# Stick-breaking attention: computing the softplus log terms on ScalarE straight from the PSUM scores

A Trainium2 kernel in raw Bass, reviewed for correctness before it was run.

## The reference

~~~python
import jax, jax.numpy as jnp
from jax import lax
import numpy as np
D_MODEL = 1024
BATCH = 1
SEQ = 256
DEPTH = 2
MEM_LEN = 256
HEAD_DIM = 64
N_SELF_HEADS = 12
N_KV_HEADS_SWA = 3
N_CROSS_HEADS = 4
SWA_WINDOW = 128
BLOCK = 128
ROPE_THETA = 10000.0
D_FF = 3584
N_EXPERTS = 8
TOP_K = 2
RMS_EPS = 1e-6
N_MIXERS = 2
MAX_START = 4096
SELF_W = N_SELF_HEADS * HEAD_DIM
KV_W_SWA = N_KV_HEADS_SWA * HEAD_DIM
CROSS_W = N_CROSS_HEADS * HEAD_DIM
IN_W_SWA = SELF_W + 2 * KV_W_SWA + CROSS_W
IN_W_SB = 3 * SELF_W + CROSS_W
MIX_W = SELF_W + CROSS_W
kernel_name = "hybrid_swa_stickbreak_memx_moe"
def rms_norm(x, g):
    xf = x.astype(jnp.float32)
    var = jnp.mean(xf * xf, axis=-1, keepdims=True)
    return (xf * lax.rsqrt(var + RMS_EPS) * g.astype(jnp.float32)).astype(x.dtype)
def rope(x, positions):
    inv_freq = ROPE_THETA ** (-jnp.arange(0, HEAD_DIM, 2, dtype=jnp.float32) / HEAD_DIM)
    ang = positions.astype(jnp.float32)[..., None] * inv_freq
    cos = jnp.cos(ang)[:, :, None, :]
    sin = jnp.sin(ang)[:, :, None, :]
    xf = x.astype(jnp.float32)
    x1, x2 = jnp.split(xf, 2, axis=-1)
    out = jnp.concatenate([x1 * cos - x2 * sin, x2 * cos + x1 * sin], axis=-1)
    return out.astype(x.dtype)
def swa_sink_attention(q, k, v, sinks):
    B, S, Hq, hd = q.shape
    Hkv = k.shape[2]
    G = Hq // Hkv
    nb = S // BLOCK
    scale = hd ** -0.5
    qb = q.reshape(B, nb, BLOCK, Hkv, G, hd)
    def band(t):
        tb = t.reshape(B, nb, BLOCK, Hkv, hd)
        prev = jnp.pad(tb[:, :-1], ((0, 0), (1, 0), (0, 0), (0, 0), (0, 0)))
        return jnp.concatenate([prev, tb], axis=2)
    kband, vband = band(k), band(v)
    scores = jnp.einsum('bnqhgd,bnkhd->bnhgqk', qb, kband,
                        preferred_element_type=jnp.float32) * scale
    qi = jnp.arange(BLOCK)[:, None]
    kj = jnp.arange(2 * BLOCK)[None, :]
    diff = qi + BLOCK - kj
    in_win = (diff >= 0) & (diff < SWA_WINDOW)
    blk = jnp.arange(nb)[:, None]
    key_ok = (blk * BLOCK + kj - BLOCK) >= 0
    mask = in_win[None, :, :] & key_ok[:, None, :]
    scores = jnp.where(mask[None, :, None, None], scores, -jnp.inf)
    sink = sinks.astype(jnp.float32).reshape(Hkv, G)[None, None, :, :, None, None]
    m = jnp.maximum(jnp.max(scores, axis=-1, keepdims=True), sink)
    p = jnp.exp(scores - m)
    denom = jnp.sum(p, axis=-1, keepdims=True) + jnp.exp(sink - m)
    probs = (p / denom).astype(v.dtype)
    out = jnp.einsum('bnhgqk,bnkhd->bnqhgd', probs, vband)
    return out.reshape(B, S, Hq * hd)
def stick_breaking_attention(q, k, v):
    B, S, H, hd = q.shape
    nb = S // BLOCK
    scale = hd ** -0.5
    qb = q.reshape(B, nb, BLOCK, H, hd).transpose(1, 0, 3, 2, 4)
    kt = k.transpose(0, 2, 1, 3)
    vt = v.transpose(0, 2, 1, 3)
    s_idx = jnp.arange(S)
    def one_block(args):
        q_blk, blk = args
        z = jnp.einsum('bhqd,bhkd->bhqk', q_blk, kt,
                       preferred_element_type=jnp.float32) * scale
        t_idx = blk * BLOCK + jnp.arange(BLOCK)
        causal = s_idx[None, :] < t_idx[:, None]
        log_1m = jnp.where(causal, jax.nn.log_sigmoid(-z), 0.0)
        later = lax.cumsum(log_1m, axis=3, reverse=True) - log_1m
        w = jnp.where(causal, jnp.exp(jax.nn.log_sigmoid(z) + later), 0.0)
        return jnp.einsum('bhqk,bhkd->bhqd', w.astype(vt.dtype), vt)
    out = lax.map(one_block, (qb, jnp.arange(nb)))
    return out.transpose(1, 0, 3, 2, 4).reshape(B, S, H * hd)
def memory_cross_attention(qc, mem_n, w_mem_kv):
    B, S, _ = qc.shape
    kv = mem_n @ w_mem_kv
    km, vm = jnp.split(kv, 2, axis=-1)
    qh = qc.reshape(B, S, N_CROSS_HEADS, HEAD_DIM)
    km = km.reshape(B, MEM_LEN, N_CROSS_HEADS, HEAD_DIM)
    vm = vm.reshape(B, MEM_LEN, N_CROSS_HEADS, HEAD_DIM)
    scores = jnp.einsum('bshd,bmhd->bhsm', qh, km,
                        preferred_element_type=jnp.float32) * (HEAD_DIM ** -0.5)
    probs = jax.nn.softmax(scores, axis=-1).astype(vm.dtype)
    out = jnp.einsum('bhsm,bmhd->bshd', probs, vm)
    return out.reshape(B, S, CROSS_W)
def token_mixing(h, mem, positions, mixer, p):
    B, S, _ = h.shape
    xn = rms_norm(h, p['attn_pre_g'])
    proj = xn @ p['w_in']
    if mixer == 0:
        q, k, v, qc = jnp.split(proj, [SELF_W, SELF_W + KV_W_SWA, SELF_W + 2 * KV_W_SWA], axis=-1)
        q = rope(q.reshape(B, S, N_SELF_HEADS, HEAD_DIM), positions)
        k = rope(k.reshape(B, S, N_KV_HEADS_SWA, HEAD_DIM), positions)
        v = v.reshape(B, S, N_KV_HEADS_SWA, HEAD_DIM)
        self_out = swa_sink_attention(q, k, v, p['sinks'])
    else:
        q, k, v, qc = jnp.split(proj, [SELF_W, 2 * SELF_W, 3 * SELF_W], axis=-1)
        q = q.reshape(B, S, N_SELF_HEADS, HEAD_DIM)
        k = k.reshape(B, S, N_SELF_HEADS, HEAD_DIM)
        v = v.reshape(B, S, N_SELF_HEADS, HEAD_DIM)
        self_out = stick_breaking_attention(q, k, v)
    mem_n = rms_norm(mem, p['mem_g'])
    cross_out = memory_cross_attention(qc, mem_n, p['w_mem_kv'])
    mixed = jnp.concatenate([self_out, cross_out], axis=-1) @ p['w_out']
    return h + rms_norm(mixed, p['attn_post_g'])
def swiglu(x, w_gate, w_up, w_down):
    return (jax.nn.silu(x @ w_gate) * (x @ w_up)) @ w_down
def moe_swiglu(x, w_router, w_gate, w_up, w_down):
    B, S, D = x.shape
    xt = x.reshape(B * S, D)
    logits = jnp.matmul(xt, w_router, preferred_element_type=jnp.float32)
    top_vals, top_idx = lax.top_k(logits, TOP_K)
    top_w = jax.nn.softmax(top_vals, axis=-1)
    gates = jnp.sum(jax.nn.one_hot(top_idx, N_EXPERTS, dtype=jnp.float32) * top_w[..., None], axis=1)
    out = jnp.zeros((B * S, D), jnp.float32)
    for e in range(N_EXPERTS):
        y = swiglu(xt, w_gate[e], w_up[e], w_down[e]).astype(jnp.float32)
        out = out + gates[:, e:e + 1] * y
    return out.astype(x.dtype).reshape(B, S, D)
def channel_mixing(h, layer_idx, p):
    xn = rms_norm(h, p['ffn_pre_g'])
    if layer_idx % 2 == 0:
        y = swiglu(xn, p['w_gate'], p['w_up'], p['w_down'])
    else:
        y = moe_swiglu(xn, p['w_router'], p['w_gate'], p['w_up'], p['w_down'])
    return h + rms_norm(y, p['ffn_post_g'])
def setup_inputs(seed: int = 0) -> dict:
    key = jax.random.key(seed)
    ks = jax.random.split(key, 32)
    f32 = jnp.float32
    def nrm(k, shape, fan_in):
        return jax.random.normal(k, shape, f32) * (fan_in ** -0.5)
    def gain(k):
        return 1.0 + 0.05 * jax.random.normal(k, (D_MODEL,), f32)
    x = jax.random.normal(ks[0], (BATCH, SEQ, D_MODEL), f32)
    mem = jax.random.normal(ks[1], (BATCH, MEM_LEN, D_MODEL), f32)
    start = jax.random.randint(ks[2], (BATCH, 1), 0, MAX_START, dtype=jnp.int32)
    positions = start + jnp.arange(SEQ, dtype=jnp.int32)[None, :]
    return {
        "x": x,
        "mem": mem,
        "positions": positions,
        "l0_attn_pre_g": gain(ks[3]),
        "l0_mem_g": gain(ks[4]),
        "l0_w_in": nrm(ks[5], (D_MODEL, IN_W_SWA), D_MODEL),
        "l0_w_mem_kv": nrm(ks[6], (D_MODEL, 2 * CROSS_W), D_MODEL),
        "l0_sinks": 0.5 * jax.random.normal(ks[7], (N_SELF_HEADS,), f32),
        "l0_w_out": nrm(ks[8], (MIX_W, D_MODEL), MIX_W),
        "l0_attn_post_g": gain(ks[9]),
        "l0_ffn_pre_g": gain(ks[10]),
        "l0_w_gate": nrm(ks[11], (D_MODEL, D_FF), D_MODEL),
        "l0_w_up": nrm(ks[12], (D_MODEL, D_FF), D_MODEL),
        "l0_w_down": nrm(ks[13], (D_FF, D_MODEL), D_FF),
        "l0_ffn_post_g": gain(ks[14]),
        "l1_attn_pre_g": gain(ks[15]),
        "l1_mem_g": gain(ks[16]),
        "l1_w_in": nrm(ks[17], (D_MODEL, IN_W_SB), D_MODEL),
        "l1_w_mem_kv": nrm(ks[18], (D_MODEL, 2 * CROSS_W), D_MODEL),
        "l1_w_out": nrm(ks[19], (MIX_W, D_MODEL), MIX_W),
        "l1_attn_post_g": gain(ks[20]),
        "l1_ffn_pre_g": gain(ks[21]),
        "l1_w_router": nrm(ks[22], (D_MODEL, N_EXPERTS), D_MODEL),
        "l1_w_gate": nrm(ks[23], (N_EXPERTS, D_MODEL, D_FF), D_MODEL),
        "l1_w_up": nrm(ks[24], (N_EXPERTS, D_MODEL, D_FF), D_MODEL),
        "l1_w_down": nrm(ks[25], (N_EXPERTS, D_FF, D_MODEL), D_FF),
        "l1_ffn_post_g": gain(ks[26]),
    }
def reference(x, mem, positions,
              l0_attn_pre_g, l0_mem_g, l0_w_in, l0_w_mem_kv, l0_sinks, l0_w_out, l0_attn_post_g,
              l0_ffn_pre_g, l0_w_gate, l0_w_up, l0_w_down, l0_ffn_post_g,
              l1_attn_pre_g, l1_mem_g, l1_w_in, l1_w_mem_kv, l1_w_out, l1_attn_post_g,
              l1_ffn_pre_g, l1_w_router, l1_w_gate, l1_w_up, l1_w_down, l1_ffn_post_g):
    layers = [
        dict(attn_pre_g=l0_attn_pre_g, mem_g=l0_mem_g, w_in=l0_w_in, w_mem_kv=l0_w_mem_kv,
             sinks=l0_sinks, w_out=l0_w_out, attn_post_g=l0_attn_post_g,
             ffn_pre_g=l0_ffn_pre_g, w_gate=l0_w_gate, w_up=l0_w_up, w_down=l0_w_down,
             ffn_post_g=l0_ffn_post_g),
        dict(attn_pre_g=l1_attn_pre_g, mem_g=l1_mem_g, w_in=l1_w_in, w_mem_kv=l1_w_mem_kv,
             w_out=l1_w_out, attn_post_g=l1_attn_post_g,
             ffn_pre_g=l1_ffn_pre_g, w_router=l1_w_router, w_gate=l1_w_gate, w_up=l1_w_up,
             w_down=l1_w_down, ffn_post_g=l1_ffn_post_g),
    ]
    h = x
    for i in range(DEPTH):
        p = layers[i]
        h = token_mixing(h, mem, positions, i % N_MIXERS, p)
        h = channel_mixing(h, i, p)
    return h
_drawn_inputs = setup_inputs
def setup_inputs(seed=0):
    import zlib
    import numpy as np
    out = dict(_drawn_inputs(seed))
    spreads = {}
    factors = {'l1_mem_g': 8.0}
    for name, (base, spread) in spreads.items():
        noise = np.random.default_rng([zlib.crc32(name.encode()), seed]).standard_normal(out[name].shape)
        drawn = base * np.exp(spread * noise) if base else spread * noise
        out[name] = __import__('jax').numpy.asarray(drawn.astype(out[name].dtype))
    for name, factor in factors.items():
        out[name] = (out[name] * factor).astype(out[name].dtype)
    return out
~~~

## The kernel before

This version passed the check below.

Parts that the change does not touch are left out, as marked.

~~~python
from contextlib import ExitStack
import concourse.bass as bass
from concourse import mybir
P = 128
D = 1024
KD = D // P
S = 256
NT = S // P
HD = 64
NH = 12
NKV = 3
NC = 4
GQ = NH // NKV
MEM = 256
FF = 3584
FB = 512
NB = FF // FB
CB = FB // P
NE = 8
CAP = P
MAX_JOBS = NE + NE // 2 - 1
EPS = 1e-6
SCALE = HD ** -0.5
THETA = 10000.0
PW = KD * FB // 2
RAW = 6
CUT = 3
NPC = 6 * NB
NEG = -1.0e30
BIG = 3.0e38
TWO_PI = 6.283185307179586
# ... lines 32 to 34 left out
ROUND = 12582912.0
ALU = mybir.AluOpType
ACT = mybir.ActivationFunctionType
AX = mybir.AxisListType
# ... lines 39 to 43 left out
NORMS = ["l0_mem_g", "l0_attn_pre_g", "l0_attn_post_g", "l0_ffn_pre_g", "l1_mem_g", "l0_ffn_post_g",
         "l1_attn_pre_g", "l1_attn_post_g", "l1_ffn_pre_g", "l1_ffn_post_g"]
MEM0, PRE0, POST0, FPRE0, MEM1, FPOST0, PRE1, POST1, FPRE1, FPOST1 = range(len(NORMS))
NORM_ORDER = [(MEM0, 0), (MEM0, 1), (PRE0, 0), (PRE0, 1), (POST0, 0), (FPRE0, 0), (POST0, 1), (FPRE0, 1),
              (MEM1, 0), (MEM1, 1), (FPOST0, 0), (PRE1, 0), (FPOST0, 1), (PRE1, 1),
              (POST1, 0), (FPRE1, 0), (POST1, 1), (FPRE1, 1), (FPOST1, 0), (FPOST1, 1)]
NORM_COUNT = {x: n + 1 for n, x in enumerate(NORM_ORDER)}
NG = 2
TURN = (1, 1, 4, 4, 5, 5, 2, 8)
USED_TURN = 27
class Banks:
# ... lines 55 to 58 left out
    def fill(self, label, bank, j=0):
        n = self.count[bank]
        self.count[bank] += 1
        self.at[label] = (bank, n + 1)
        return self.drained[bank], n + j * TURN[bank]
    def full(self, label, j=0):
        bank, n = self.at[label]
        return self.filled[bank], n + j * TURN[bank]
    def empty(self, label, j=0):
        bank, n = self.at[label]
        return self.drained[bank], n + j * TURN[bank]
    def full_sem(self, label):
        return self.filled[self.at[label][0]]
    def empty_sem(self, label):
        return self.drained[self.at[label][0]]
def trunk(nc, t):
    with ExitStack() as ctx:
        def sb(name, shape, dt=F32):
            return ctx.enter_context(nc.sbuf_tensor(name, shape, dt))
        def sem(name):
            return ctx.enter_context(nc.semaphore(name))
# ... lines 80 to 115 left out
        NU = 2 * (NKV + 1) * NT
# ... lines 117 to 128 left out
        chosen_b = sb("chosen_b", [P, NT, NE], BF16)
        ones_b = sb("ones_b", [P, P], BF16)
        before_b = sb("before_b", [P, P], BF16)
        gates = sb("gates", [P, NT, NE])
        rank = sb("rank", [P, NT, NE])
        over = sb("over", [P, 3, NE])
        over_sel = sb("over_sel", [P, 3, NE])
        junk8 = sb("junk8", [P, 16])
        slot_of = sb("slot_of", [P, NT, MAX_JOBS + 1])
        gate_of = sb("gate_of", [P, NT, MAX_JOBS + 1])
        job_f = sb("job_f", [P, 4])
        job_i = sb("job_i", [P, 4], I32)
        psum = ctx.enter_context(nc.psum_tensor("psum", [P, 8, 512], F32))
        memT = reg_a[:, :].rearrange("p (k s) -> p k s", k=KD)
        xT = reg_b[:, :].rearrange("p (k s) -> p k s", k=KD)
        probs = reg_a[:, :].rearrange("p (u b h k) -> p u b h k", u=2, b=2, h=2)
        probsT0 = reg_b[:, :].rearrange("p (u b h k q) -> p u b h k q", u=2, b=2, h=2, k=2)
        probsT1 = xn[:, :, :].rearrange("p u (b h k q) -> p u b h k q", b=2, h=2, k=2)
        rope_q = reg_a[:, 0:1024].rearrange("p (u c) -> p u c", u=2)
        rope_a = reg_a[:, 1024:1536]
        rope_b = reg_a[:, 1536:2048]
        soft = reg_a[:, 0:1536].rearrange("p (u b c) -> p u b c", u=2, b=2)
        stick = reg_b[:, 0:1536].rearrange("p (u b c) -> p u b c", u=2, b=2)
        qT = work[:, 0:1536].rearrange("p (c s) -> p c s", c=6)
        kT = work[:, 1536:3072].rearrange("p (c s) -> p c s", c=6)
        v = work[:, 3072:4608].rearrange("p (t c) -> p t c", t=NT)
        kmT = work[:, 4608:5120].rearrange("p (c s) -> p c s", c=2)
        vm = work[:, 5120:5632].rearrange("p (t c) -> p t c", t=NT)
        qcT = mixT[:, 6:8, :]
        kdup = mixT[:, 0:3, :].rearrange("p k s -> p (k s)").rearrange("p (t g u c) -> p t g u c", t=NT, g=NKV, u=2)
        act0 = work[:, 0:1024].rearrange("p (t c) -> p t c", t=2)
        hid0 = work[:, 1024:3072].rearrange("p (u t c) -> p u t c", u=2, t=NT)
        act1 = act0
        hid1 = work[:, 1024:2048].rearrange("p (u c) -> p u c", u=2)
        pick = work[:, 2560:2816].rearrange("p (t s) -> p t s", t=NT)
        pickT = work[:, 2816:3072].rearrange("p (t s) -> p t s", t=NT)
        picked_hi, picked_lo = x_hi[:, :, 0:CAP], x_lo[:, :, 0:CAP]
        y_sb = work[:, 4096:5120]
        esum = memb
        def unit(u, layer, i, tt):
            if layer == 0 and i < NKV:
                return u, layer, i, tt, qT, kT, (0, (tt + 1) * P), v, 0
            return u, layer, i, tt, qcT, kmT, (0, MEM), vm, 0
        UNITS0 = [unit(NT * i + tt, 0, i, tt) for i in range(NKV + 1) for tt in range(NT)]
        UNITS1 = [unit(len(UNITS0) + tt, 1, NKV, tt) for tt in range(NT)]
        def probsT(u):
            return (probsT0 if u < len(UNITS0) else probsT1)[:, u % 2]
        def bank(b, lo=0, hi=512):
            return psum[:, b, lo:hi]
        filled = [sem(f"bank{b}_filled") for b in range(8)]
        drained = [sem(f"bank{b}_drained") for b in range(8)]
        raw_full = [sem(f"raw{s}_full") for s in range(RAW)]
        hi_ok = sem("hi_ok")
        lo_ok = sem("lo_ok")
        used = sem("used")
        part_hi = sem("part_hi")
        x_in, mem_in = [[sem(f"{name}{tt}_in") for tt in range(NT)] for name in ("x", "mem")]
        small_in = sem("small_in")
        gain_in = [sem(f"gain{i}_in") for i in range(NG)]
        consts, ident_ok = sem("consts"), sem("ident_ok")
        summed, rstd_ok, scaled, added = sem("summed"), sem("rstd_ok"), sem("scaled"), sem("added")
        act_chain, dve_chain, pool_chain = sem("act_chain"), sem("dve_chain"), sem("pool_chain")
        angles, sines = sem("angles"), sem("sines")
        roped = sem("roped")
        max_ok, exp_ok, norm_ok = sem("max_ok"), sem("exp_ok"), sem("norm_ok")
        neg_abs_ok = sem("neg_abs_ok")
        soft_a, soft_b, stick_b = sem("soft_a"), sem("soft_b"), sem("stick_b")
        gap_ok, gexp_ok, chosen_ok, tables_ok = sem("gap_ok"), sem("gexp_ok"), sem("chosen_ok"), sem("tables_ok")
        pick_ok = sem("pick_ok")
        stored = sem("stored")
        sp_step = sem("sp_step")
        bk = Banks(filled, drained)
        def cols(w, lo, hi):
            w = w.rearrange("(k p) n -> p k n", p=P)
            return [w[:, 4 * half:4 * half + 4, lo:hi] for half in range(2)]
        def down_rows(w, b):
            w = w[b * FB:(b + 1) * FB, :].rearrange("(p c) n -> p c n", c=CB)
            return [w[:, 2 * half:2 * half + 2, :] for half in range(2)]
        pieces = []
        for b in range(NB + 1):
            pieces += [(kind, b, half) for kind in "gu" for half in range(2) if b < NB]
            pieces += [("d", b - 1, half) for half in range(2) if b >= 1]
        place = {x: n for n, x in enumerate(pieces)}
        assert len(pieces) == NPC
        IN0 = [(0, 512), (512, 1024), (1024, 1152), (1152, 1408)]
        IN1 = [(i * 512, (i + 1) * 512) for i in (4, 0, 1, 2, 3)]
        loads = cols(t["l0_w_mem_kv"], 0, 512)
        for lo, hi in IN0:
            loads += cols(t["l0_w_in"], lo, hi)
        for lo in (0, 512):
            loads += cols(t["l0_w_out"], lo, lo + 512)
        FFN0 = len(loads)
        for kind, b, half in pieces:
            if kind == "d":
                loads.append(down_rows(t["l0_w_down"], b)[half])
            else:
                loads.append(cols(t["l0_w_gate" if kind == "g" else "l0_w_up"], b * FB, (b + 1) * FB)[half])
        loads += cols(t["l1_w_mem_kv"], 0, 512)
        for lo, hi in IN1:
            loads += cols(t["l1_w_in"], lo, hi)
        for lo in (0, 512):
            loads += cols(t["l1_w_out"], lo, lo + 512)
        PRE = len(loads)
        assert PRE % RAW == 0 and NPC % RAW == 0 and NPC % CUT == 0
        free_after = {}
        cut_free = {}
        job_free = {}
        def raw_at(n, c, w):
            return raw[:, n % RAW, 0:c * w].rearrange("p (c n) -> p c n", c=c)
        def cut_at(m, kind):
            c = 2 if kind == "d" else 4
            return [x[:, m % CUT, :].rearrange("p (c n) -> p c n", c=c) for x in (w_hi, w_lo)]
        block = ctx.enter_context(nc.Block())
        @block.tensor
        def _(pe):
            n_raw = [0]
            class Block:
                def __init__(self, w=FB):
                    self.n, self.w = n_raw[0], w
                    for n in (self.n, self.n + 1):
                        pe.wait_ge(raw_full[n % RAW], 16 * (n // RAW + 1))
                    n_raw[0] += 2
                def at(self, k, lo, hi):
                    return raw_at(self.n + k // 4, 4, self.w)[:, k % 4, lo:hi]
                def done(self, label):
                    free_after[self.n] = free_after[self.n + 1] = bk.full(label)
            def begin(label, b):
                s, n = bk.fill(label, b)
                if n > 0:
                    pe.wait_ge(s, n)
            def end(ins, label):
# ... lines 260 to 292 left out
            def rows(label, b, srcT, tt, w, lo, hi, at=0, first=True, last=True):
# ... lines 294 to 298 left out
                if last:
                    end(ins, label)
                return ins
            def turned_cols(label, b, w, los):
                begin(label, b)
# ... lines 304 to 307 left out
                end(ins, label)
                return ins
            def scores(u, layer, i, tt, q, k, keys):
                lo, hi = keys
# ... lines 312 to 331 left out
            def weigh(u, i, nk, val, kt0):
# ... lines 333 to 335 left out
                for s2 in range(2):
                    for b in range(2):
                        h = (0 if i < NKV else 2 * s2 + b) * HD + (i * HD if i < NKV else 0)
                        for kt in range(nk):
                            ins = pe.matmul(psum[HD * b:HD * b + HD, 6 + u % 2, s2 * P:(s2 + 1) * P],
                                            val[:, kt0 + kt, h:h + HD], probsT(u)[:, b, s2, kt, :],
                                            start=(kt == 0), stop=(kt == nk - 1), skip_group_check=True)
# ... lines 343 to 409 left out
            def thrice(out, x, w, first, last):
                pe.matmul(out, x[0], w[0], start=first, stop=False, skip_group_check=True)
                pe.matmul(out, x[0], w[1], start=False, stop=False, skip_group_check=True)
                return pe.matmul(out, x[1], w[0], start=False, stop=last, skip_group_check=True)
            rot = [0]
            n_used = [0]
# ... lines 416 to 526 left out
            def stick_sum(p):
                pe.wait_ge(soft_b, p + 1)
                for b in range(2):
                    bb = 2 * (p % 3) + b
                    begin(("zc", p, b), bb)
                    pe.matmul(bank(bb, 0, 256), upper_neg[:, :], soft[:, p % 2, b, 0:256], start=False,
                              stop=False, skip_group_check=True)
                    pe.matmul(bank(bb, P, 2 * P), ones_neg[:, :], soft[:, p % 2, b, 256:384], start=False,
                              stop=False, skip_group_check=True)
                    ins = pe.matmul(bank(bb, 256, 384), upper_neg[:, :], soft[:, p % 2, b, 256:384],
                                    start=False, stop=True, skip_group_check=True)
                    end(ins, ("zc", p, b))
            def stick_weigh(p):
                pe.wait_ge(stick_b, p + 1)
                begin(("os", p), 6 + p % 2)
                for b in range(2):
                    h = (2 * p + b) * HD
                    o = psum[HD * b:HD * b + HD, 6 + p % 2, :]
                    pe.matmul(o[:, 0:256], v[:, 0, h:h + HD], stick[:, p % 2, b, 0:256], start=True,
                              stop=False, skip_group_check=True)
# ... lines 547 to 551 left out
            NP = NH // 2
            for s in range(NP + 2):
                if s < NP:
                    stick_scores(s)
                if 1 <= s <= NP:
                    stick_sum(s - 1)
                if s >= 2:
                    stick_weigh(s - 2)
            project_out(1, [("os", NP - 1), ("os", NP - 2)] + [("o", u[0]) for u in UNITS1])
            pe.wait_ge(small_in, 16 * 3)
            begin(("logits",), 0)
# ... lines 563 to 596 left out
            with pe.Fori(0, n_jobs) as j:
                def jbegin(label, b):
                    pe.wait_ge(*bk.fill(label, b, j))
                def jcut(m, kind):
                    pe.wait_ge(lo_ok, NPC * j + (NPC + m + 1))
                    return cut_at(m, kind)
                def use(ins, m):
                    ins.then_inc(used, 1)
# ... lines 605 to 681 left out
        def _(act):
            links = [0]
            def link(ins):
                links[0] += 1
                ins.then_inc(act_chain, 1)
                act.wait_ge(act_chain, links[0])
            def copy(label, out, src, scale=None):
                act.wait_ge(*bk.full(label))
                act.activation(out, src, ACT.Copy, scale=1.0 if scale is None else scale)\
                    .then_inc(bk.empty_sem(label), 1)
            def square_sum(norm, tt, out, src):
# ... lines 693 to 698 left out
            def exps(u, i, layer, nk):
                act.wait_ge(max_ok, u + 1)
                for b in range(2):
                    for s2 in range(2):
                        x = probs[:, u % 2, b, s2, 0:nk * P]
                        ins = act.activation(x, x, ACT.Exp, bias=nmax[:, u, 2 * s2 + b:2 * s2 + b + 1],
                                             accum_out=psum_e[:, u, 2 * s2 + b:2 * s2 + b + 1])
                if layer == 0 and i < NKV:
                    ins = act.activation(esink[:, u, :], esink[:, u, :], ACT.Exp)
                ins.then_inc(exp_ok, 1)
            def turned_probs(u, nk):
# ... lines 710 to 749 left out
            act.activation(rope_s[:, 2, :, :], rope_s[:, 0, :, :], ACT.Sin)
            act.activation(rope_s[:, 3, :, :], rope_s[:, 1, :, :], ACT.Sin, scale=-1.0,
                           bias=halfpi[:, 0:1]).then_inc(sines, 1)
            for tt in range(NT):
# ... lines 754 to 759 left out
                    copy(label, qT[:, 0:4, tt * P:(tt + 1) * P] if tag == "a" else
                         qT[:, 4:6, tt * P:(tt + 1) * P],
                         bank(bk.at[label][0], 0, n * P).rearrange("p (c s) -> p c s", c=n))
            attend(UNITS0)
            def post_norm(norm, tt, labels, out):
                for hf in range(2):
                    act.wait_ge(*bk.full(labels + (tt, hf)))
                square_sum(norm, tt, out[:, tt, :], psum[:, 2 * tt:2 * tt + 2, :].rearrange("p a b -> p (a b)"))
            def pre_norm(norm, tt, n_added):
                act.wait_ge(added, n_added + tt + 1)
                square_sum(norm, tt, xn[:, tt, :], hres[:, tt, :])
            def raise_f0(tt):
                for hf in range(2):
                    label = ("f0T", tt, hf)
                    raise_part(label, x_hi[:, 4 * hf:4 * hf + 4, tt * P:(tt + 1) * P],
                               bank(bk.at[label][0]).rearrange("p (c s) -> p c s", c=4))
            post_norm(POST0, 0, ("mix", 0), xn)
            pre_norm(FPRE0, 0, 0)
            cut_high0(0)
            cut_high0(1)
            post_norm(POST0, 1, ("mix", 0), xn)
            raise_f0(0)
            pre_norm(FPRE0, 1, 0)
            cut_high0(2)
            raise_f0(1)
            for tt in range(NT):
                act.wait_ge(*bk.full(("f0T", tt, 1)))
                square_sum(MEM1, tt, xn[:, tt, :], memb[:, tt, :])
            for i, (kind, b, half) in enumerate(pieces):
                tt = half
                if kind == "g":
                    label = ("g0", b, tt)
                    act.wait_ge(*bk.full(label))
                    if b >= 1:
                        act.wait_ge(*bk.empty(("u0", b - 1, tt)))
                    act.activation(act0[:, tt, :], bank(bk.at[label][0]), ACT.Silu)\
                        .then_inc(bk.empty_sem(label), 1)
                if (kind == "g" and b >= 1) or (kind, b) == ("d", NB - 2):
                    hb = b - 1 if kind == "g" else NB - 1
                    raise_part(("h0T", hb, tt), h_hi[:, tt, :], bank(7))
                if i + CUT < NPC:
                    cut_high0(i + CUT)
            temp = mixT[:, :, :].rearrange("p (t a) s -> p t (a s)", t=NT)
            post_norm(FPOST0, 0, ("y0",), temp)
            pre_norm(PRE1, 0, 2)
            drain_turned("mem1T", memT)
            post_norm(FPOST0, 1, ("y0",), temp)
            pre_norm(PRE1, 1, 2)
            copy(("kmT", 1), kmT, bank(4).rearrange("p (c s) -> p c s", c=2))
            copy(("vm", 1), vm, bank(5).rearrange("p (c s) -> p c s", c=2))
            drain_turned("x1T", xT)
            def heads(i, dst, scale=None):
                copy(("p", i), dst, bank(bk.at["p", i][0]).rearrange("p (c s) -> p c s", c=2), scale)
            copy(("v1b", 0), v[:, 0, 512:768], bank(6, 0, 256))
            copy(("qcT", 1), qcT, bank(4).rearrange("p (c s) -> p c s", c=2))
            for u, *_ in UNITS1:
                exps(u, NKV, 1, MEM // P)
            heads(0, qT[:, 0:2, :], SCALE)
            for u, *_ in UNITS1:
                turned_probs(u, MEM // P)
            heads(2, qT[:, 4:6, :], SCALE)
            for u, _, i, tt, *_ in UNITS1:
                mixed(u, i, tt)
            heads(4, kT[:, 2:4, :])
            copy(("v1a", 0), v[:, 0, 0:512], bank(0))
            def log_terms(p):
                x = soft[:, p % 2, :, :]
                act.wait_ge(neg_abs_ok, p + 1)
                link(act.activation(x, x, ACT.Exp))
                act.activation(x, x, ACT.Ln, bias=1.0).then_inc(soft_a, 1)
            def stick_exp(p):
                for b in range(2):
                    act.wait_ge(*bk.full(("zc", p, b)))
                if p >= 2:
                    act.wait_ge(*bk.full(("os", p - 2)))
                for b in range(2):
                    ins = act.activation(stick[:, p % 2, b, :], bank(2 * (p % 3) + b, 0, 384), ACT.Exp)
                    ins.then_inc(bk.empty_sem(("zc", p, b)), 1)
            NP = NH // 2
            for s in range(NP + 2):
                if s < NP:
                    log_terms(s)
                if 1 <= s <= NP:
                    stick_exp(s - 1)
                if s >= 2:
                    copy(("os", s - 2), mixT[:, s - 2, :], bank(6 + s % 2, 0, 256))
            def cut_high1(j, m):
                i = m - CUT
                free = None
                if i >= 0:
                    last = job_free[i]
                    free = bk.full(last, j) if isinstance(last, tuple) else (used, last + USED_TURN * j)
                cut_high(m, m, (16 * NPC // RAW) * j + 16 * (PRE // RAW + m // RAW + 1), free)
            cut_high1(0, 0)
            cut_high1(0, 1)
            post_norm(POST1, 0, ("mix", 1), xn)
            pre_norm(FPRE1, 0, 4)
            post_norm(POST1, 1, ("mix", 1), xn)
            drain_turned("f1T", xT, [0])
            cut_high1(0, 2)
            pre_norm(FPRE1, 1, 4)
            drain_turned("f1T", xT, [1])
            act.wait_ge(gap_ok, 1)
            act.activation(gate2[:, :, 1:2], gate2[:, :, 0:1], ACT.Exp).then_inc(gexp_ok, 1)
            def gathered(label, hf, j=0):
                raise_part(label, picked_hi[:, 4 * hf:4 * hf + 4, :],
                           bank(4 + hf).rearrange("p (k s) -> p k s", k=4), j)
            for hf in range(2):
                gathered(("pre-gather", hf), hf)
            act.wait_ge(tables_ok, 1)
            n_jobs = act.value_load(job_i[0:1, 3:4], min_val=NE, max_val=MAX_JOBS)
            with act.Fori(0, n_jobs) as j:
                def full(label):
                    act.wait_ge(*bk.full(label, j))
                def jcopy(label, out, src):
                    full(label)
                    act.activation(out, src, ACT.Copy).then_inc(bk.empty_sem(label), 1)
                for i, (kind, b, half) in enumerate(pieces):
                    if (kind, half) == ("g", 1):
                        full(("g", b))
                        act.activation(act1[:, b % 2, :], bank(bk.at["g", b][0]), ACT.Silu)\
                            .then_inc(bk.empty_sem(("g", b)), 1)
                        if b >= 1:
                            raise_part(("T", b - 1), h_hi[:, (b - 1) % 2, :], bank(7), j)
                    if (kind, b, half) == ("d", 0, 0):
                        jcopy(("pickT",), pickT, bank(6, 0, 256).rearrange("p (t s) -> p t s", t=NT))
                    if (kind, b, half) == ("d", NB - 2, 0):
                        raise_part(("T", NB - 1), h_hi[:, (NB - 1) % 2, :], bank(7), j)
                    if i == NPC - 1:
                        jcopy(("y", 0), y_sb[:, 0:512], bank(0))
                    cut_high1(j, i + CUT)
                for hf in range(2):
                    gathered(("gather", hf), hf, j)
            act.wait_ge(tables_ok, 2)
# ... lines 894 to 896 left out
        def _(dve):
            links = [0]
            def link(ins):
                links[0] += 1
                ins.then_inc(dve_chain, 1)
                dve.wait_ge(dve_chain, links[0])
            def copy(label, out, src, scale=None):
                dve.wait_ge(*bk.full(label))
                ins = dve.tensor_copy(out, src) if scale is None else \
                    dve.tensor_scalar(out, src, scale, None, ALU.mult)
                ins.then_inc(bk.empty_sem(label), 1)
            def scale_rows(norm, tt, out, src, labels=()):
# ... lines 909 to 920 left out
            def post_norm(norm, tt, labels, out):
                scale_rows(norm, tt, out[:, tt, :], psum[:, 2 * tt:2 * tt + 2, :].rearrange("p a b -> p (a b)"))
                for hf in range(2):
                    dve.sem_inc(bk.empty_sem(labels + (tt, hf)), 1)
# ... lines 925 to 927 left out
            def row_max(u, layer, i, tt, nk):
# ... lines 929 to 933 left out
                K = nk * P
# ... lines 935 to 950 left out
                if layer == 0 and i < NKV:
                    link(dve.scalar_tensor_tensor(out=nmax[:, u, :], in0=nmax[:, u, :], scalar=-1.0,
                                                  in1=nsinks[:, 4 * i:4 * i + 4], op0=ALU.mult, op1=ALU.min))
                    dve.tensor_tensor(esink[:, u, :], nmax[:, u, :], sinks[:, 4 * i:4 * i + 4], ALU.add)\
                        .then_inc(max_ok, 1)
# ... lines 956 to 1007 left out
            for part in (TP1, TP2, TP3):
                link(dve.scalar_tensor_tensor(out=a, in0=n, scalar=-part, in1=a, op0=ALU.mult, op1=ALU.add))
            link(dve.tensor_scalar(a, a, 3.1415925, -3.1415925, ALU.min, ALU.max))
            link(dve.tensor_scalar(n, a, -1.0, None, ALU.mult))
            dve.tensor_tensor(n, a, n, ALU.max).then_inc(angles, 1)
# ... lines 1013 to 1051 left out
                    label = ("f0T", tt, hf)
                    part = (slice(None), slice(4 * hf, 4 * hf + 4), slice(tt * P, (tt + 1) * P))
                    lower_part(label, x_lo[part], bank(bk.at[label][0]).rearrange("p (c s) -> p c s", c=4),
                               x_hi[part])
            post_norm(POST0, 0, ("mix", 0), xn)
            pre_norm(FPRE0, 0, hres)
            cut_rest(0, FFN0, 1)
            cut_rest(1, FFN0 + 1, 2)
            post_norm(POST0, 1, ("mix", 0), xn)
            lower_f0(0)
            pre_norm(FPRE0, 1, hres)
            cut_rest(2, FFN0 + 2, 3)
            lower_f0(1)
            for tt in range(NT):
                scale_rows(MEM1, tt, memb[:, tt, :], memb[:, tt, :])
            for i, (kind, b, half) in enumerate(pieces):
                tt = half
                if (kind == "g" and b >= 1) or (kind, b) == ("d", NB - 2):
                    hb = b - 1 if kind == "g" else NB - 1
                    lower_part(("h0T", hb, tt), h_lo[:, tt, :], bank(7), h_hi[:, tt, :])
                if kind == "u":
                    label = ("u0", b, tt)
                    dve.wait_ge(*bk.empty(("g0", b, tt)))
                    dve.wait_ge(*bk.full(label))
                    dve.tensor_tensor(hid0[:, b % 2, tt, :].rearrange("p (c q) -> p q c", c=CB),
                                      act0[:, tt, :].rearrange("p (q c) -> p q c", c=CB),
                                      bank(bk.at[label][0]).rearrange("p (q c) -> p q c", c=CB),
                                      ALU.mult).then_inc(bk.empty_sem(label), 1)
                if i + CUT < NPC:
                    cut_rest(i + CUT, FFN0 + i + CUT, i + CUT + 1)
            temp = mixT[:, :, :].rearrange("p (t a) s -> p t (a s)", t=NT)
            post_norm(FPOST0, 0, ("y0",), temp)
            pre_norm(PRE1, 0, hres)
            drain_turned("mem1T", memT)
            post_norm(FPOST0, 1, ("y0",), temp)
            pre_norm(PRE1, 1, hres)
            drain_turned("x1T", xT)
            def heads(i, dst, scale=None):
                copy(("p", i), dst, bank(bk.at["p", i][0]).rearrange("p (c s) -> p c s", c=2), scale)
            copy(("v1b", 1), v[:, 1, 512:768], bank(7, 0, 256))
            for u, layer, g, tt, *_ in UNITS1:
                row_max(u, layer, g, tt, MEM // P)
            for u, layer, g, tt, *_ in UNITS1:
                normalise(u, layer, g, MEM // P)
            heads(1, qT[:, 2:4, :], SCALE)
            for u, *_ in UNITS1:
                turned_probs(u, MEM // P)
            heads(3, kT[:, 0:2, :])
            heads(5, kT[:, 4:6, :])
            copy(("v1a", 1), v[:, 1, 0:512], bank(1))
            def softplus(p):
                x = soft[:, p % 2, :, :]
                dve.wait_ge(soft_a, p + 1)
                for b in range(2):
                    dve.scalar_tensor_tensor(out=x[:, b, :], in0=bank(2 * (p % 3) + b, 0, 384), scalar=0.0,
                                             in1=x[:, b, :], op0=ALU.max, op1=ALU.add)\
                        .then_inc(bk.empty_sem(("z", p, b)), 1)
                for b in range(2):
                    dve.wait_ge(*bk.empty(("z", p, b)))
                clear(x).then_inc(soft_b, 1)
            def clear(x):
                dve.tensor_tensor(x[:, :, 0:P], x[:, :, 0:P], clamp[:, :].unsqueeze(1).to_broadcast((P, 2, P)),
                                  ALU.min)
                return dve.tensor_tensor(x[:, :, 2 * P:3 * P], x[:, :, 2 * P:3 * P],
                                         clamp[:, :].unsqueeze(1).to_broadcast((P, 2, P)), ALU.min)
            def neg_abs(p):
                for b in range(2):
                    dve.wait_ge(*bk.full(("z", p, b)))
                if p >= 2:
                    dve.wait_ge(*bk.full(("zc", p - 2, 1)))
                z = psum[:, 2 * (p % 3):2 * (p % 3) + 2, 0:384]
                x = soft[:, p % 2, :, :]
                link(dve.tensor_scalar(x, z, -1.0, None, ALU.mult))
                dve.scalar_tensor_tensor(out=x, in0=z, scalar=1.0, in1=x, op0=ALU.mult, op1=ALU.min)\
                    .then_inc(neg_abs_ok, 1)
            NP = NH // 2
            neg_abs(0)
            for s in range(NP + 1):
                if s < NP:
                    softplus(s)
                if s + 1 < NP:
                    neg_abs(s + 1)
                if s >= 1:
                    for b in range(2):
                        dve.wait_ge(*bk.empty(("zc", s - 1, b)))
                    clear(stick[:, (s - 1) % 2, :, :]).then_inc(stick_b, 1)
            cut_rest(0, 0, NPC + 1)
            cut_rest(1, 1, NPC + 2)
            post_norm(POST1, 0, ("mix", 1), xn)
            pre_norm(FPRE1, 0, hres)
            post_norm(POST1, 1, ("mix", 1), xn)
            drain_turned("f1T", xT, [0])
            cut_rest(2, 2, NPC + 3)
            pre_norm(FPRE1, 1, hres)
            drain_turned("f1T", xT, [1])
            dve.wait_ge(*bk.full(("logits",)))
            dve.tensor_copy(logits[:, :, :], bank(0, 0, NT * NE).rearrange("p (t e) -> p t e", t=NT))\
                .then_inc(bk.empty_sem(("logits",)), 1)
            dve.wait_ge(*bk.empty(("logits",)))
            for tt in range(NT):
                ins = dve.max(top_v[:, tt, :], logits[:, tt, :])
            link(ins)
            for tt in range(NT):
                dve.max_index(top_i[:, tt, :], top_v[:, tt, :], logits[:, tt, :])
            dve.tensor_tensor(gate2[:, :, 0:1], top_v[:, :, 1:2], top_v[:, :, 0:1], ALU.subtract)\
                .then_inc(gap_ok, 1)
            dve.wait_ge(gap_ok, 1)
            link(dve.tensor_copy(top_f[:, :, :], top_i[:, :, :]))
            for tt in range(NT):
                for c in range(2):
                    ins = dve.tensor_scalar(mask2[:, tt, c, :], iota_s[:, 0:NE], top_f[:, tt, c:c + 1], None,
                                            ALU.is_equal)
            link(ins)
            dve.tensor_tensor(chosen_b[:, :, :], mask2[:, :, 0, :], mask2[:, :, 1, :], ALU.add)\
                .then_inc(chosen_ok, 1)
            link(dve.tensor_tensor(chosen[:, :, :], mask2[:, :, 0, :], mask2[:, :, 1, :], ALU.add))
            dve.wait_ge(*bk.full(("rank",)))
            dve.tensor_copy(over[:, 0, :], bank(5, 2 * NE, 3 * NE))
            dve.scalar_tensor_tensor(out=rank[:, :, :], in0=bank(5, 0, NT * NE).rearrange("p (t e) -> p t e", t=NT),
                                     scalar=1.0, in1=chosen[:, :, :], op0=ALU.add, op1=ALU.mult)\
                .then_inc(bk.empty_sem(("rank",)), 1)
            dve.wait_ge(*bk.empty(("rank",)))
            link(dve.tensor_scalar(slot_of[:, :, 0:NE], rank[:, :, :], -1.0, None, ALU.add))
            for tt in range(NT):
                ins = dve.tensor_scalar(pick[:, tt, :], iota_s[:, :], slot_of[:, tt, 0:1], None, ALU.is_equal)
            ins.then_inc(pick_ok, 1)
            dve.wait_ge(gexp_ok, 1)
            link(dve.tensor_scalar(gate2[:, :, 2:3], gate2[:, :, 1:2], 1.0, None, ALU.add))
            link(dve.reciprocal(gate2[:, :, 2:3], gate2[:, :, 2:3]))
            link(dve.tensor_tensor(gate2[:, :, 3:4], gate2[:, :, 1:2], gate2[:, :, 2:3], ALU.mult))
            for tt in range(NT):
                ins = dve.tensor_scalar(gates[:, tt, :], mask2[:, tt, 0, :], gate2[:, tt, 2:3], None, ALU.mult)
            link(ins)
            for tt in range(NT):
                ins = dve.scalar_tensor_tensor(out=gates[:, tt, :], in0=mask2[:, tt, 1, :],
                                               scalar=gate2[:, tt, 3:4], in1=gates[:, tt, :],
                                               op0=ALU.mult, op1=ALU.add)
            link(ins)
            dve.memset(slot_of[:, :, NE + 3:MAX_JOBS + 1], -1.0)
            dve.memset(gate_of[:, :, NE + 3:MAX_JOBS + 1], 0.0)
            dve.tensor_copy(gate_of[:, :, 0:NE], gates[:, :, :])
            link(dve.tensor_scalar(over[:, 1, :], over[:, 0, :], float(CAP), None, ALU.is_gt))
            link(dve.tensor_tensor_scan(over[:, 2, :], ones[:, 0:NE], over[:, 1, :], 0.0, ALU.mult, ALU.add))
            for o in range(3):
                ins = dve.scalar_tensor_tensor(out=over_sel[:, o, :], in0=over[:, 2, :], scalar=float(o + 1),
                                               in1=over[:, 1, :], op0=ALU.is_equal, op1=ALU.mult)
            link(ins)
# ... lines 1199 to 1260 left out
        def _(pool):
# ... lines 1262 to 1271 left out
            def where(m, lo, cmp, fill, step, ch):
                x = m[:, lo:lo + P]
                return pool.affine_select(out=x, in_=x, compare_op=cmp, fill=fill, base=0, pattern=[[step, P]],
                                          channel_multiplier=ch)
            def inverse_rms(norm, tt):
# ... lines 1277 to 1307 left out
        def _(sp):
# ... lines 1309 to 1339 left out
            def cut_of(j, m):
                return lo_ok, NPC * j + (NPC + m - RAW + 1)
            for m in range(RAW):
                expert_load(0, m, free_after[PRE + m - RAW])
# ... lines 1344 to 1363 left out
_INS = ["x", "mem", "positions", "l0_attn_pre_g", "l0_mem_g", "l0_w_in", "l0_w_mem_kv", "l0_sinks", "l0_w_out",
# ... lines 1365 to 1367 left out
def kernel(**inputs):
# ... lines 1369 to 1373 left out
    for name in _INS:
        a = np.ascontiguousarray(inputs[name])
        arrays[f"in_{name}"] = a
        t[name] = nc.dram_tensor(f"in_{name}", a.shape, mybir.dt.from_np(a.dtype), kind="ExternalInput").ap()
    t["out"] = nc.dram_tensor("out", (1, S, D), F32, kind="ExternalOutput").ap()
    trunk(nc, t)
    r = run_bass_kernel_spmd(nc, [arrays], core_ids=[0])
    return r.results[0]["out"]
~~~

## The change

The stick-breaking stage needs log(1 + exp(-|z|)) for each pair of heads. VectorE used to form -|z| from PSUM in two instructions and hand it to ScalarE through `neg_abs_ok`. The new version has ScalarE read the scores itself with `ACT.Abs`, fold the minus sign into `Exp` with `scale=-1.0`, and then take `Ln` as before. This takes two PSUM passes and one engine handoff per head pair off VectorE and lets ScalarE start on pair p+1 without waiting for the VectorE work of pair p.

~~~diff
--- before.py
+++ after.py
@@ -190,9 +190,8 @@
         act_chain, dve_chain, pool_chain = sem("act_chain"), sem("dve_chain"), sem("pool_chain")
         angles, sines = sem("angles"), sem("sines")
         roped = sem("roped")
         max_ok, exp_ok, norm_ok = sem("max_ok"), sem("exp_ok"), sem("norm_ok")
-        neg_abs_ok = sem("neg_abs_ok")
         soft_a, soft_b, stick_b = sem("soft_a"), sem("soft_b"), sem("stick_b")
         gap_ok, gexp_ok, chosen_ok, tables_ok = sem("gap_ok"), sem("gexp_ok"), sem("chosen_ok"), sem("tables_ok")
         pick_ok = sem("pick_ok")
         stored = sem("stored")
@@ -821,12 +820,18 @@
             for u, _, i, tt, *_ in UNITS1:
                 mixed(u, i, tt)
             heads(4, kT[:, 2:4, :])
             copy(("v1a", 0), v[:, 0, 0:512], bank(0))
+            def z_view(p):
+                return psum[:, 2 * (p % 3):2 * (p % 3) + 2, 0:384]
             def log_terms(p):
+                for b in range(2):
+                    act.wait_ge(*bk.full(("z", p, b)))
                 x = soft[:, p % 2, :, :]
-                act.wait_ge(neg_abs_ok, p + 1)
-                link(act.activation(x, x, ACT.Exp))
+                if p >= 2:
+                    act.wait_ge(*bk.full(("zc", p - 2, 1)))
+                link(act.activation(x, z_view(p), ACT.Abs))
+                link(act.activation(x, x, ACT.Exp, scale=-1.0))
                 act.activation(x, x, ACT.Ln, bias=1.0).then_inc(soft_a, 1)
             def stick_exp(p):
                 for b in range(2):
                     act.wait_ge(*bk.full(("zc", p, b)))
@@ -1113,25 +1118,12 @@
                 dve.tensor_tensor(x[:, :, 0:P], x[:, :, 0:P], clamp[:, :].unsqueeze(1).to_broadcast((P, 2, P)),
                                   ALU.min)
                 return dve.tensor_tensor(x[:, :, 2 * P:3 * P], x[:, :, 2 * P:3 * P],
                                          clamp[:, :].unsqueeze(1).to_broadcast((P, 2, P)), ALU.min)
-            def neg_abs(p):
-                for b in range(2):
-                    dve.wait_ge(*bk.full(("z", p, b)))
-                if p >= 2:
-                    dve.wait_ge(*bk.full(("zc", p - 2, 1)))
-                z = psum[:, 2 * (p % 3):2 * (p % 3) + 2, 0:384]
-                x = soft[:, p % 2, :, :]
-                link(dve.tensor_scalar(x, z, -1.0, None, ALU.mult))
-                dve.scalar_tensor_tensor(out=x, in0=z, scalar=1.0, in1=x, op0=ALU.mult, op1=ALU.min)\
-                    .then_inc(neg_abs_ok, 1)
             NP = NH // 2
-            neg_abs(0)
             for s in range(NP + 1):
                 if s < NP:
                     softplus(s)
-                if s + 1 < NP:
-                    neg_abs(s + 1)
                 if s >= 1:
                     for b in range(2):
                         dve.wait_ge(*bk.empty(("zc", s - 1, b)))
                     clear(stick[:, (s - 1) % 2, :, :]).then_inc(stick_b, 1)
~~~

## The check

The check is the build for the chip, then a run in the instruction-level simulator with its race detector on. The run must end, and the outputs must be finite and agree with the reference within bounds. The ways it can end:

A. it passes
B. a data race: two accesses to the same memory (SBUF, PSUM or DRAM) that nothing orders, a PSUM bank conflict among them
C. a semaphore race: a wait that different increments can meet, or an increment or clear that is not ordered with a wait and can change what the wait sees
D. deadlock or hang: instructions wait on each other for ever, whether the build finds the cycle, the simulator stops, or the run times out
E. NaN or inf turns up in an output or on the way
F. wrong values: finite, but they differ from the reference by more than the check allows
G. a read of memory that was never written or still holds another tile's data, or an access out of bounds
H. the build refuses the kernel: no space, an operand or instruction that the hardware rules do not allow, or a check of the builder such as low-precision accumulation
I. the chip stops the program with an error

## The review, before the run

**Overwriting `soft[:, p % 2]`.** This is the main risk, because the first writer of the buffer moves from VectorE to ScalarE.
- For p >= 2 the last readers are the matmuls of `stick_sum(p - 2)`. ScalarE now waits on `bk.full(("zc", p - 2, 1))`, which the last matmul of b = 1 raises. Matmuls complete in order, so the b = 0 reads are covered too.
- VectorE's two `clear(x)` writes of pair p-2 precede `soft_b`, which `stick_sum` waits for with `pe.wait_ge(soft_b, p + 1)`. They are therefore ordered before the new ScalarE write through PE.
- For p = 0 and 1, `soft` lies over `probs` in `reg_a`. VectorE normalises `probs`, PE transposes it, and ScalarE's own `mixed(u, i, tt)` for UNITS1 consumes the PE result before `log_terms(0)`. The old users are finished.

**PSUM z banks.** `z_view(p)` is the same slice that `neg_abs` read: banks 2(p%3) and 2(p%3)+1, columns 0:384.
- ScalarE waits on `bk.full(("z", p, b))` for both b, so PE has finished writing. The old code read the same columns, so the change adds no unwritten bytes.
- ScalarE is now a second reader, yet only VectorE raises `bk.empty_sem(("z", p, b))`. That is sufficient. Abs, Exp and Ln are chained, Ln raises `soft_a`, and `softplus` waits on `soft_a` before it reads and drains. PE's accumulating `zc` write waits for that drain, so it cannot overlap the ScalarE read.
- The PSUM page of the Trainium skill warns that two engines reading one bank and quadrant collide. ScalarE's Abs and VectorE's softplus on one pair are separated by `soft_a`. Different pairs in flight use different banks: p=0 has 0,1; p=1 has 2,3; p=2 has 4,5. Reuse of 0,1 at p=3 waits for `zc(0)` to be drained.
- One ScalarE instruction over two banks already occurs in `post_norm`.

**Same-engine hazards.** Exp reads what Abs wrote, and Ln reads what Exp wrote. Both Abs and Exp are wrapped in `link`, which increments `act_chain` and waits for the running total. The chain grows by 2 per pair instead of 1, and `links[0]` counts it.

**Counts.** `soft_a` and `soft_b` still rise once per pair, six in all. `neg_abs_ok` loses its only visible increment and wait together. `filled` semaphores are raised by PE only, so the new ScalarE waits have one source.

**Deadlock, trip by trip.**
- ScalarE s=0 needs z(0). PE needs q, k and the `v1a` drains, all earlier in the ScalarE and VectorE programs.
- ScalarE s=1 needs z(1), which PE issues before `stick_sum(0)`. It then needs `zc(0)`, fed by softplus(0), which needs only `soft_a` = 1.
- ScalarE s=2 needs `zc(0,1)`, already consumed by `stick_exp(0)` at s=1, and z(2).
- ScalarE s=3 needs z(3) in banks 0,1, whose `zc(0)` drain ScalarE gave at s=1. `stick_exp(2)` needs `os(0)`, which needs `stick_b` = 1 from VectorE s=1.
- Later trips repeat this. Removing `neg_abs(s + 1)` from VectorE only loosens its order.

**Lost ordering.** ScalarE may now run `log_terms(s + 1)` during `softplus(s)`. They use opposite halves of `soft` and different bank pairs. `clear(stick)` still waits for `bk.empty(("zc", s - 1, b))`, and `stick_exp(p)` still waits for `os(p - 2)`.

**Numerics and shapes.** Both sides are [P, 2, 384]. exp(-1·|z|) equals exp(min(z, -z)), with the same storage rounding in `soft`. The exponent is never positive, so Exp lies in [0, 1] and Ln(1 + x) is finite.

**Build.** The ScalarE page of the Trainium skill lists abs among the fillers present in every table set, so Abs can share a set with Exp and Ln. A scale of -1.0 is already used with Sin.

**Least trusted place.** `link(act.activation(x, z_view(p), ACT.Abs))`: a function not seen elsewhere in the shown code, on an engine that is now the first writer of this buffer. The waits in front of it cover each earlier user found.

Chances: A 93%, B 2%, C 1%, D 1%, E 0.5%, F 0.5%, G 0.5%, H 1%, I 0.5%.

Forecast: A

## The result

The version passed the check.

## Which parts matter

Each of these was run through the same check:

- the change without its part at lines 194 to 194 (from `neg_abs_ok = sem("neg_abs_ok")`) of the kernel before: passed the check

## Why

The version ran to the end with finite, agreeing outputs, and the race detector reported nothing that failed the check. The reasons below are read from the code. The only extra run shown concerns the semaphore declaration.

**Scores in PSUM.** PE writes z(p) into banks 2(p % 3) and 2(p % 3) + 1. ScalarE now reads them first, after `act.wait_ge(*bk.full(("z", p, b)))` for both values of b. VectorE no longer has its own wait for z to be filled. Its `softplus(p)` reads the same banks after `dve.wait_ge(soft_a, p + 1)`. `soft_a` is raised by the Ln of `log_terms(p)`, which follows the z waits on ScalarE. The order from PE to VectorE is now transitive through ScalarE, and it is complete.

**Release of the z banks.** ScalarE became a reader but raises no drain for z. Only `softplus` does, with `.then_inc(bk.empty_sem(("z", p, b)), 1)`. That is enough, because the Abs read ends before Exp starts, Exp before Ln, and Ln before `soft_a`. `begin(("zc", p, b), bb)` lets PE accumulate into the bank only after that drain. If `softplus` did not wait for `soft_a`, both its drain and its `soft_b` could come early, and the Abs could meet the PE write (not run).

**Two readers at once.** While VectorE runs `softplus(s)`, ScalarE may run `log_terms(s + 1)`. With banks taken modulo 3 and `soft` halves modulo 2, pairs s and s + 1 share neither. For s = 0 these are banks 0, 1 against 2, 3, and halves 0 against 1.

**Reuse of `soft[:, p % 2]`.** For p = 2 the earlier readers are the matmuls of `stick_sum(0)`. In ScalarE code order, trip s = 1 runs `stick_exp(0)`, which waits for `bk.full(("zc", 0, b))` for both b, and trip s = 2 then runs `log_terms(2)`. The explicit wait `act.wait_ge(*bk.full(("zc", p - 2, 1)))` therefore repeats what ScalarE has already waited for. Leaving it out should not break this order (not run). VectorE's writes into the same half come after `soft_a`, so they inherit the order as well.

**Chain inside ScalarE.** Abs writes x, Exp reads and rewrites x, and Ln reads it. `link` raises `act_chain` and waits for `links[0]`, once after Abs and once after Exp. A bare `act.activation(x, z_view(p), ACT.Abs)` would have left Exp's read of x unordered (not run).

**Values.** The old code formed min(-z, z), which is -|z|. The new code stores |z| and applies `scale=-1.0` inside Exp. Both give exp(-|z|), which lies between 0 and 1, so `ACT.Ln` with `bias=1.0` stays finite. Without the scale, Ln would see 1 + exp(|z|), and the result would be too large by |z| (not run).

**Progress.** PE issues `stick_scores(s)` before `stick_sum(s - 1)`. ScalarE issues `log_terms(s)` before `stick_exp(s - 1)`. VectorE issues `softplus(s)` before `clear(stick)` of s - 1. All three engines keep the same stage order. Dropping `neg_abs` removes work and waits from VectorE, and the waits that ScalarE gains are on PE fills that come earlier in this order.

**What the evidence does not settle.** With the deletion of `neg_abs_ok = sem("neg_abs_ok")` left out, the check still passed. The unused semaphore did no harm here, so that deletion is tidying. No run tests any one of the new waits or links alone. The body of `stick_scores` is left out above, so its z writes are known only through their labels and the old reads.

## On a chip

The simulator pass does not show that a chip will have an activation table set loaded that holds Abs, Exp and Ln when each runs. The Trainium skill's page "ScalarE: Activation LUTs" says abs is a filler in every set, that one set holds both exp and ln, and that a function missing from the active set gives wrong results without a fault, which the compiler back end normally prevents by placing the loads. No chip run is shown.

## The review in hindsight

The forecast was right. The step that decided it was following the z drain: "Abs, Exp and Ln are chained, Ln raises `soft_a`, and `softplus` waits on `soft_a` before it reads and drains." That closes the danger of a new reader that raises no drain of its own.

One gap is real but small. The review did not say outright that VectorE lost its own waits on `("z", p, b)` and `("zc", p - 2, 1)` together with `neg_abs`. Its order after PE's score writes is now only transitive through `soft_a`. Its order after the matmul reads of the old half of `soft` is transitive too, through `soft_a` and through the `zc` drains of pair p-2 that VectorE waits for before `clear(stick)` one trip earlier. The review's facts imply this, but it deserved its own line.

The overwrite section rested on the explicit zc wait. The deadlock section noticed that `stick_exp(0)` had already waited for the same event, without concluding that the guard is redundant.

## What to carry to other kernels

When the first reader of a PSUM bank moves to another engine, check that whoever still drains the bank waits for the new reader to finish. Check also which waits the old engine lost with the deleted code, and whether a later semaphore still carries each of them. Here a single `soft_a` carries them because the Ln that raises it comes after the same waits on ScalarE, and it also means that the Abs read has ended, because Ln comes after Abs on the same engine. A pass with a small part left out speaks only for that part.
